# A change to a kernel

A Trainium2 kernel in Tile. Each change is traced through the code before it is run; then its result is given, and at the end why.

## The inputs

From the reference program:

~~~python
D_MODEL = 1024
BATCH = 1
SEQ = 512
DEPTH = 1
CHUNK = 64
EPS = 1e-6
D_CONV = D_MODEL
CONV_K = 31
SSM_EXPAND = 2
D_INNER = SSM_EXPAND * D_MODEL
SSM_HEADDIM = 64
SSM_HEADS = D_INNER // SSM_HEADDIM
SSM_GROUPS = 4
SSM_HPG = SSM_HEADS // SSM_GROUPS
SSM_STATE = 128
SSM_CONV_K = 4
N_BRANCHES = 2
IN_GLU = 2 * D_CONV
IN_Z = D_INNER
IN_XBC = D_INNER + 2 * SSM_GROUPS * SSM_STATE
IN_DT = SSM_HEADS
IN_GATE = N_BRANCHES * D_MODEL
D_IN_PROJ = IN_GLU + IN_Z + IN_XBC + IN_DT + IN_GATE
MOE_GROUPS = 8
MOE_EXPERTS_PER_GROUP = 8
N_EXPERTS = MOE_GROUPS * MOE_EXPERTS_PER_GROUP
MOE_TOP_K = 2
D_FF_EXPERT = D_MODEL // 2
MOE_BLOCK = 128
DEPTH_2 = 2
HEAD_DIM = 64
SB_HEADS = 8
SB_WIDTH = SB_HEADS * HEAD_DIM
NSA_HEADS = 8
NSA_KV_HEADS = 2
NSA_GROUP = NSA_HEADS // NSA_KV_HEADS
NSA_WIDTH = NSA_HEADS * HEAD_DIM
NSA_KV_WIDTH = NSA_KV_HEADS * HEAD_DIM
NSA_BRANCHES = 3
CMP_LEN = 32
CMP_STRIDE = 16
CMP_HIDDEN = 256
SEL_BLOCK = 64
SEL_TOP_N = 8
WINDOW = 512
def setup_inputs(seed=0):
    out = dict(first_inputs(seed))
    for name, value in second_inputs(seed + 1).items():
        if name != "x":
            out[name + "_2"] = value
    return out
def setup_inputs(seed=0):
    import zlib
    import numpy as np
    out = dict(_drawn_inputs(seed))
    spreads = {}
    factors = {'b_ada': 2.82,
     'norm1_g': 8.0,
     'cv_dw_b': 8.0,
     'cv_ln_g': 8.0,
     'cv_ln_b': 8.0,
     'ssm_conv_b': 8.0,
     'd_skip': 16.03,
     'ssm_norm_g': 8.0,
     'norm2_g': 6.066,
     'b_grp': 8.0,
     'b_er': 8.0,
     'norm_g_2': 5.763,
     'q_norm_g_2': 8.0,
     'k_norm_g_2': 8.0,
     'cmp_pe_2': 3.986,
     'cmp_b1_2': 8.0}
    for name, (base, spread) in spreads.items():
        noise = np.random.default_rng([zlib.crc32(name.encode()), seed]).standard_normal(out[name].shape)
        drawn = base * np.exp(spread * noise) if base else spread * noise
        out[name] = jnp.asarray(drawn.astype(out[name].dtype))
    for name, factor in factors.items():
        out[name] = (out[name] * factor).astype(out[name].dtype)
    return out
~~~

## The kernel

This version passes the check below. Parts that the changes do not touch are left out, as marked.

~~~python
import math
from contextlib import nullcontext
import numpy as np
import concourse.bass as bass
import concourse.tile as tile
from concourse import mybir
F32 = mybir.dt.float32
R32 = mybir.dt.float32r
I32 = mybir.dt.int32
AF = mybir.ActivationFunctionType
ALU = mybir.AluOpType
AX = mybir.AxisListType
PSUM = bass.MemoryType.PSUM
P = 128
T = 512
NT = T // P
D = 1024
KD = D // P
# ... lines 19 to 24 left out
DLAST = (4,7,11)
FI = 1
AHEAD = 3
RAW = 10
WHM = (1,4)
NPE = 1
SLOTS = 21
# ... lines 32 to 41 stand in the diff
    return ap[idx].to_broadcast(shape[:pos] + [n] + shape[pos:])
class Kernel:
    def __init__(self, tc, I, out):
        self.tc, self.nc, self.I, self.out = tc, tc.nc, I, out
        self.rawn = 2048
    def f(self, name="f", dt=F32, shape=None):
        return self.sp.tile(shape or [P, 512], dt, tag="s", name=name)
    def wload(self, src, kt, cols):
        raw = self.wr.tile([P, kt, cols], F32, tag="wraw", name="wraw")
        self.nc.sync.dma_start(raw, src.rearrange("(k p) c -> p k c", p=P))
        return raw
    def wsplit(self, src):
        parts, n = [], min(src.shape[1], 512 // src.shape[2])
        for k0 in range(0, src.shape[1], n):
            v = src[:, k0:k0 + n]
            hi, lo = (self.wh.tile(list(v.shape), R32, tag="w" + n, name="w" + n) for n in ("hi", "lo"))
# ... lines 58 to 62 left out
    def behind(self, i):
        return self.tc.issue_after(self.first[i]) if self.first else nullcontext()
    def split_to(self, hi, lo, src, scale=1.0):
        nc = self.nc
        nc.scalar.activation(hi, src, AF.Copy, scale=scale)
        if scale == 1.0:
            nc.vector.tensor_sub(lo, src, hi.bitcast(F32))
        else:
            nc.vector.scalar_tensor_tensor(lo, src, scale, hi.bitcast(F32), op0=ALU.mult, op1=ALU.subtract)
    def split(self, src, scale=1.0, name="sp"):
        hi = self.f(name + "h", R32, list(src.shape))
        lo = self.f(name + "l", R32, list(src.shape))
        self.split_to(hi, lo, src, scale)
# ... lines 76 to 78 left out
        mm(ps, lh, rh, start=start, stop=False)
        mm(ps, lh, rl, start=False, stop=False)
        mm(ps, ll, rh, start=False, stop=stop)
    def mm_ps(self, shape=None, name="mm"):
        return self.pm.tile(shape or [P, 512], F32, tag="mm", name=name)
    def aux_ps(self, shape=None, name="ax"):
        return self.pa.tile(shape or [P, 512], F32, tag="ax", name=name)
    def proj_fm(self, src, xh, xl, kt, ncols):
        step = self.rawn // kt
        for c0 in range(0, ncols, step):
            cs = min(step, ncols - c0)
            raw = self.wload(src[:, c0:c0 + cs], kt, cs)
            for m0 in range(0, cs, P):
                w = self.wsplit(raw[:, :, m0:m0 + P])
                ps = self.mm_ps()
# ... lines 94 to 96 left out
    def proj_tm(self, src, xh, xl, kt, cols, pss=None):
        pss = pss or [self.mm_ps([P, cols]) for _ in range(NT)]
# ... lines 99 to 106 left out
    def cols_of(self, rows):
        return self.cols_load(rows)(self.aux_ps)
    def cols_load(self, rows):
        nc, n = self.nc, 0
        st = self.f("rows", shape=[P, P])
        at = []
        for r in rows:
            k = r.shape[0]
            self.dq.dma_start(st[n:n + k], r)
# ... lines 116 to 118 left out
        def done(ps):
            ps = ps([P, P])
            nc.tensor.transpose(ps[:, :n], st[:n], self.ident[:n, :n])
            t = self.mp.tile([P, n], F32, name=f"cols{self.ncols}")
# ... lines 123 to 126 left out
    def row_bc(self, src, n, name, pool=None):
        t = pool.tile([P, n], F32, tag="s", name=name) if pool else self.mp.tile([P, n], F32, name=name)
        self.dq.dma_start(t, bass.AP(tensor=src.tensor, offset=src.offset, ap=[[0, P], [1, n]]))
        return t
    def rstd(self, ss, n, scale, name):
        nc = self.nc
        nc.vector.tensor_scalar(ss, ss, scale, EPS, op0=ALU.mult, op1=ALU.add)
# ... lines 134 to 154 left out
    def tile(self, tag, name, dt=F32, shape=None):
        return self.sp.tile(shape or [P, 512], dt, tag=tag, name=name, bufs=TAGS[tag])
    def mixer_in(self):
        nc, I = self.nc, self.I
        h = [self.tile("p", "x") for _ in range(2 * NT)]
        st = self.f("c8", shape=[KD, P])
        nc.scalar.dma_start(st, I["c"].rearrange("o (k p) -> (o k) p", p=P))
# ... lines 162 to 165 left out
        ps = self.aux_ps([P, KD])
        nc.tensor.transpose(ps, st, self.ident[:KD, :KD])
        cc = self.mp.tile([P, KD], F32, name="cc")
        cth = self.f("cth", shape=[P, KD])
        nc.scalar.activation(cth, ps, AF.Tanh, scale=0.5)
        nc.vector.tensor_scalar(cth, cth, 1.0, 0.5, op0=ALU.add, op1=ALU.mult)
        nc.vector.tensor_mul(cc, cth, ps)
        ss = self.mp.tile([P, NT], F32, name="ss1")
        half = self.mp.tile([P, NT, 2], F32, name="ssh")
# ... lines 175 to 178 left out
        nc.vector.tensor_add(ss, half[:, :, 0], half[:, :, 1])
        nc.vector.tensor_scalar(ss, ss, 1.0 / D, EPS, op0=ALU.mult, op1=ALU.add)
        nc.gpsimd.tensor_tensor(ss, ss, self.mhalf[:, :NT], op=ALU.pow)
        xn = []
        for j in range(NT):
            for q in range(2):
                xn.append(self.tile("p", "xn"))
# ... lines 186 to 192 stand in the diff
        g1c, self.dwb, self.lng, self.lnb, self.scb, self.sng = self.cols_of(
            [v8(n) for n in ("norm1_g", "cv_dw_b", "cv_ln_g", "cv_ln_b", "ssm_conv_b", "ssm_norm_g")])
        (self.scw,) = self.cols_of([I["ssm_conv_w"][0].rearrange("k (t p) -> (k t) p", p=P)])
        dw = I["cv_dw_w"][0].rearrange("k (t p) -> (k t) p", p=P)
        dwa, dwb = [self.cols_of([dw[124 * i:124 * (i + 1)]])[0] for i in range(2)]
        self.dwh = self.mp.tile([P, 248], F32, name="dwh")
        nc.gpsimd.tensor_scalar(self.dwh[:, :124], dwa, 0.5, None, op0=ALU.mult)
        nc.gpsimd.tensor_scalar(self.dwh[:, 124:], dwb, 0.5, None, op0=ALU.mult)
        bsh, bsc = self.cols_of([I["b_ada"][0, i * D:(i + 1) * D].rearrange("(k p) -> k p", p=P) for i in range(2)])
        nc.vector.scalar_tensor_tensor(bsc, bsc, 1.0, g1c, op0=ALU.add, op1=ALU.mult)
        pc = [self.aux_ps([P, 8]) for _ in range(2)]
        for part in (0, 2, 1, 3):
# ... lines 205 to 210 left out
            for k in range(KD):
                raw = self.tile("l", "wada")
                loads.append(nc.sync.dma_start(raw, I["w_ada"][0][k * P:(k + 1) * P, part * 512:(part + 1) * 512]))
                if k < NPE:
                    column(raw, cc[:, k:k + 1], part < 2 and k == 0, False)
                elif k == NPE:
                    nc.vector.tensor_scalar(acc, raw, cc[:, k:k + 1], None, op0=ALU.mult)
# ... lines 218 to 224 stand in the diff
        nh, nl = [], []
        for k in range(KD):
            if k % 4 == 0:
                h = slice(k, k + 4)
                nc.vector.tensor_add(sh1[:, h], pc[k // 4][:, 0:4], bsh[:, h])
                nc.vector.tensor_mul(sc1[:, h], pc[k // 4][:, 4:8], g1c[:, h])
                nc.vector.tensor_add(sc1[:, h], sc1[:, h], bsc[:, h])
            ps = pst[k]
            t = self.f("n1t")
            if k % 2:
                nc.vector.tensor_scalar(t, ps, sc1[:, k:k + 1], sh1[:, k:k + 1], op0=ALU.mult, op1=ALU.add)
            else:
                nc.scalar.activation(t, ps, AF.Identity, scale=sc1[:, k:k + 1], bias=sh1[:, k:k + 1])
            a = self.n1p.tile([P, T], R32, name=f"n1h{k}")
            b = self.n1p.tile([P, T], R32, name=f"n1l{k}")
            nc.scalar.activation(a, t, AF.Copy)
# ... lines 241 to 248 stand in the diff
        nc, I = self.nc, self.I
        s = slice(part * 512, (part + 1) * 512)
        acc = []
        def step(k):
            raw = self.tile("w", "wada")
            with self.tc.issue_after(self.last_ada.ins):
                nc.sync.dma_start(raw, I["w_ada"][0][k * P:(k + 1) * P, s])
            if k == 0:
# ... lines 257 to 259 left out
                nc.scalar.activation(acc[0], raw, AF.Copy, scale=cc[:, 0:1])
                nc.gpsimd.tensor_tensor(acc[0][0:1], acc[0][0:1], b, op=ALU.add)
            else:
                nc.scalar.activation(raw, raw, AF.Copy, scale=cc[:, k:k + 1])
                nc.gpsimd.tensor_tensor(acc[0], acc[0], raw, op=ALU.add)
        def last():
            ps = self.aux_ps()
# ... lines 267 to 270 left out
        return [lambda k=k: step(k) for k in range(KD)] + [last]
    def steps_of(self, W, nh, nl):
        nc, I = self.nc, self.I
# ... lines 274 to 276 left out
        a_row = self.mp.tile([P, 32], F32, name="a_row")
# ... lines 278 to 282 left out
        pt = self.aux_ps()
# ... lines 284 to 287 left out
        ts = self.f("dts", shape=[64, T])
        nc.scalar.copy(ts, pt[:64])
        i2 = self.mp.tile([64, 32], F32, name="i2")
        nc.vector.tensor_add(i2, self.ident[:64, 0:32], self.ident[:64, 32:64])
        pdt = self.aux_ps([P, NT, 32])
        for j in range(NT):
            nc.tensor.matmul(pdt[:, j], ts[:, j * P:(j + 1) * P], i2, start=True, stop=True)
        dt = self.mp.tile([P, NT, 32], F32, name="dt")
# ... lines 296 to 308 left out
        ad = self.mp.tile([P, NT, 32], F32, name="ad")
        nc.vector.tensor_tensor(ad, dt, bc(a_row, 1, NT), op=ALU.mult)
        self.adh = self.mp.tile([P, NT, 32], R32, name="adh")
        self.adl = self.mp.tile([P, NT, 32], R32, name="adl")
        self.split_to(self.adh, self.adl, ad)
        pcs = self.aux_ps([P, 3, NT * 32])
        for i, m in enumerate((self.upi, self.los, self.ones)):
            nc.tensor.matmul(pcs[:, i], m, ad.rearrange("p a b -> p (a b)"), start=True, stop=True)
        self.dec = self.mp.tile([P, 3, NT, 32], F32, name="dec")
        nc.scalar.activation(self.dec.rearrange("p i a b -> p i (a b)"), pcs, AF.Exp)
        self.dth = self.mp.tile([P, NT, 32], F32, name="dth")
        nc.vector.tensor_scalar(self.dth, dt, 0.5, None, op0=ALU.mult)
        nc.vector.tensor_scalar(dsk, dsk, 0.5, None, op0=ALU.mult)
        self.dsk = dsk
    def conv4(self, ps, ct, tag):
        nc, scw = self.nc, self.scw
# ... lines 325 to 338 stand in the diff
        fm = lambda a, b: self.proj_fm(W[:, a:b], nh, nl, KD, b - a)
        G["x"] = []
        for m, ps in fm(4096 + 512 * g, 4096 + 512 * (g + 1)):
            G["x"].append(self.conv4(ps, 4 * g + m, "p"))
            yield
        for n, at in (("b", 16), ("c", 20)):
            for _, ps in fm(4096 + P * (at + g), 4096 + P * (at + g + 1)):
# ... lines 346 to 350 left out
        for u in range(2):
            c = 2048 + 512 * g + 256 * u
            pss = [self.mm_ps([P, 2, 256]) for _ in range(2)]
            for k0 in range(0, KD, 4):
# ... lines 355 to 364 left out
                if k0:
                    for j in range(NT):
                        z = self.f("z", shape=[P, 256])
                        o = pss[j // 2][:, j % 2]
                        nc.scalar.activation(z, o, AF.Tanh, scale=0.5)
# ... lines 370 to 372 left out
    def ssd(self, g, ci, G):
# ... lines 374 to 383 left out
        px = self.aux_ps()
        for m in range(4):
            nc.tensor.transpose(px[:, m * P:(m + 1) * P], G["x"][m][:, t], self.ident)
        pb = self.aux_ps([P, 3, P])
# ... lines 388 to 391 left out
        cbm = self.qp.tile([P, P], F32, tag="q", name="cbm")
# ... lines 393 to 400 left out
        if ci < NT - 1:
            bt = self.qp.tile([P, 2, P], R32, tag="bt", name="bt")
# ... lines 403 to 407 left out
        if ci < NT - 1:
            pst = self.aux_ps()
            self.mm3(pst, bt[:, 0], bt[:, 1], xdh, xdl, True, True)
            st = self.tile("st", "st")
            if prev is None:
                nc.scalar.copy(st, pst)
            else:
                nc.gpsimd.tensor_tensor(v3(st), v3(prev[0]), hb(self.dec[:, 2, ci, hs]), op=ALU.mult)
                nc.vector.tensor_tensor(st, st, pst, op=ALU.add)
            sh, sl = self.tile("sh", "sth", R32), self.tile("sh", "stl", R32)
            self.split_to(sh, sl, st)
            G["prev"] = (st, sh, sl)
        Gs = []
        for u in range(2):
            hu = slice(8 * g + 4 * u, 8 * g + 4 * u + 4)
            pg = self.aux_ps([P, 4, P])
# ... lines 424 to 436 left out
        if prev is not None:
            po = self.aux_ps()
# ... lines 439 to 442 left out
        pyd = self.aux_ps()
# ... lines 444 to 449 left out
        sq = self.qp.tile([P, 1], F32, tag="q1", name="sq")
# ... lines 451 to 454 left out
        nc.scalar.activation(ysk, ysk, AF.Copy, scale=sq)
        yield
        pt = self.aux_ps([P, 4, P])
# ... lines 458 to 463 left out
    def mixer(self):
        nc, I = self.nc, self.I
        W = I["w_in"][0]
        cc, nh, nl, last = self.mixer_in()
        groups = [{} for _ in range(4)]
        with self.tc.issue_after(last.ins):
            for _ in self.group_in(0, W, nh, nl, groups[0]):
                if len(groups[0]["x"]) == 4 and "b" not in groups[0]:
                    self.steps_of(W, nh, nl)
        vecs, pool = [], []
# ... lines 474 to 494 stand in the diff
            for (m, psa), (_, psb) in zip(pa, pb):
                th = self.f("uth")
                nc.scalar.activation(th, psb, AF.Tanh, scale=0.5)
                u = self.tile("c", "upad", shape=[P, T + 30])
                nc.gpsimd.memset(u[:, 0:30], 0.0)
                nc.vector.scalar_tensor_tensor(u[:, 30:], th, 1.0, psa, op0=ALU.add, op1=ALU.mult)
                conv31(m, u)
                yield
        def gates():
            for m, ps in self.proj_fm(W[:, 7200:9248], nh, nl, KD, 2 * D):
                th = self.f("gth")
                nc.scalar.activation(th, ps, AF.Tanh, scale=0.5)
                nc.scalar.dma_start(self.gd[m], th)
# ... lines 508 to 510 left out
        for part in range(4, 12):
            pool.extend(self.ada_late(part, cc))
# ... lines 513 to 519 left out
        def fill(fills, n, v, p):
            for _ in range(n):
                if fills:
                    next(fills.pop(0))
                for i, (lst, c) in enumerate(((vecs, v), (pool, p))):
# ... lines 525 to 547 left out
        for lst in (vecs, pool):
            while lst:
                lst.pop(0)()
    def mixer_out(self):
        nc, I = self.nc, self.I
# ... lines 553 to 555 left out
        for g in range(4):
            for m in range(4):
                b, a = ((self.yp, self.yq)[g // 2].tile([P, T], R32, tag="y", name="y" + n) for n in "lh")
# ... lines 559 to 562 left out
                nc.scalar.activation(a, v, AF.Copy, scale=c)
# ... lines 564 to 567 left out
        def ssm_out():
            for ms in ((0, 1, 2), (3, 4, 5), (6, 7)):
                pss = [self.mm_ps() for _ in ms]
# ... lines 571 to 576 left out
                for m, ps in zip(ms, pss):
                    th = self.tile("mx", "gs")
                    with self.tc.issue_after(behind.ins):
                        nc.sync.dma_start(th, self.gd[8 + m])
                    nc.vector.scalar_tensor_tensor(th, th, 1.0, ps, op0=ALU.add, op1=ALU.mult)
                    mix.append(th)
# ... lines 583 to 586 left out
        ucv = []
        for m in range(KD):
            ucv.append(self.tile("u", "ucv2"))
            with self.tc.issue_after(behind.ins):
                self.behind_ucv = nc.sync.dma_start(ucv[m], self.ud[m])
        pmu = self.aux_ps()
        mm(pmu, self.ones, self.usum, start=True, stop=True)
        sq = self.f("lnq")
        for m in range(KD):
            nc.vector.scalar_tensor_tensor(ucv[m], pmu, -1.0 / D, ucv[m], op0=ALU.mult, op1=ALU.add)
            if m == 0:
                nc.scalar.activation(sq, ucv[m], AF.Square)
            else:
                t = self.f("lnt")
                nc.scalar.activation(t, ucv[m], AF.Square)
                nc.gpsimd.tensor_add(sq, sq, t)
        pvar = self.aux_ps()
        mm(pvar, self.ones, sq, start=True, stop=True)
        rs = self.f("lnr")
        nc.scalar.activation(rs, pvar, AF.Sqrt, scale=1.0 / D, bias=self.epsc)
        nc.vector.reciprocal(rs, rs)
        uh, ul = [], []
        for m in range(KD):
            u = ucv[m]
            nc.vector.tensor_mul(u, u, rs)
            nc.scalar.activation(u, u, AF.Identity, scale=self.lng[:, m:m + 1], bias=self.lnb[:, m:m + 1])
            th = self.f("uth")
            nc.scalar.activation(th, u, AF.Tanh, scale=0.5)
            nc.vector.scalar_tensor_tensor(u, th, 1.0, u, op0=ALU.add, op1=ALU.mult)
# ... lines 616 to 622 left out
        for m, ps in self.proj_fm(I["w_cv_out"][0], uh, ul, KD, D):
            th = self.f("gc")
            nc.sync.dma_start(th, self.gd[m])
            nc.vector.scalar_tensor_tensor(th, th, 1.0, ps, op0=ALU.add, op1=ALU.mult)
            nc.gpsimd.tensor_add(th, mix[m], th)
            a, b = (self.yp.tile([P, T], R32, tag="y", name="mx" + n) for n in "hl")
            self.split_to(a, b, th, 0.5)
# ... lines 630 to 632 left out
    def mix_out(self, mh, ml):
        nc, I = self.nc, self.I
# ... lines 635 to 640 left out
        g1 = [self.row_bc(self.modd[q], 512, "g1", self.sp) for q in range(2)]
# ... lines 642 to 645 left out
        def residual(j, q, ps, eng):
            t, h = self.f("mo"), self.acc[:, j, half(q)]
            nc.vector.tensor_tensor(t, ps, g1[q], op=ALU.mult)
            eng.tensor_add(h, h, t)
            junk = self.f("junk")
            nc.scalar.activation(junk, h, AF.Square, accum_out=sq[:, j, q:q + 1])
        def turn(j, q):
            ps = self.aux_ps([P, 4, P])
            for k in range(4):
                nc.tensor.transpose(ps[:, k], self.acc[:, j, q * 512 + k * P:q * 512 + (k + 1) * P], self.ident)
            turned[j, q] = self.f("hT", shape=[P, 4, P])
            nc.scalar.copy(turned[j, q], ps)
# ... lines 658 to 662 left out
        def scaled(j):
# ... lines 664 to 666 left out
            nc.vector.scalar_tensor_tensor(self.lg[:, j], pl[:, j], rj, bias, op0=ALU.mult, op1=ALU.add)
        def rows(j):
            a = self.np_.tile([P, KD, P], R32, name=f"n2h{j}")
            b = self.np_.tile([P, KD, P], R32, name=f"n2l{j}")
            for q in range(2):
# ... lines 672 to 674 left out
                else:
                    nc.scalar.activation(t, self.acc[:, j, half(q)], AF.Copy, scale=r[:, j:j + 1])
                    nc.gpsimd.tensor_mul(t, t, sc[q])
                nc.gpsimd.tensor_add(t, t, sh[q])
# ... lines 679 to 686 left out
        wr = self.tp.tile([P, KD, 72], F32, name="wrt")
        nc.scalar.dma_start(wr[:, :, 0:8], I["w_grp"][0].rearrange("(k p) e -> p k e", p=P))
        nc.scalar.dma_start(wr[:, :, 8:72], I["w_er"][0].rearrange("(k p) e -> p k e", p=P))
# ... lines 690 to 692 left out
        sh, sc = [], []
        for q in range(2):
            sh.append(self.row_bc(self.modd[2 + q], 512, "sh2", self.sp))
            sc.append(self.row_bc(self.modd[4 + q], 512, "sc2", self.sp))
            g = self.row_bc(I["norm2_g"][:, half(q)], 512, "n2g", self.sp)
# ... lines 698 to 712 left out
        pss = self.proj_tm(W[:, half(0)], mh, ml, KD, 512, [self.aux_ps() for _ in range(NT)])
        ca, cb, cc, cd, cg = cols(self.mm_ps)
        pb = self.mm_ps([1, 72])
        for k in range(KD):
            mm(pb, (ca, cb)[k // 4][:, k % 4:k % 4 + 1], wr[:, k], start=k == 0, stop=False)
# ... lines 718 to 720 left out
        pb = self.mm_ps([P, 72])
        mm(pb, self.ones[0:1, :], brow, start=True, stop=True)
        bias = self.mt([P, 72], "bias")
        nc.scalar.copy(bias, pb)
# ... lines 725 to 728 left out
        nc.vector.tensor_tensor(wr2, wr, bc(scc, 2, 72), op=ALU.mult)
        for j, ps in enumerate(pss):
            residual(j, 0, ps, nc.gpsimd)
        wt = []
        for k0 in range(0, KD, 2):
            raw = self.wload(W[k0 * P:(k0 + 2) * P, half(1)], 2, 512)
            for k in range(2):
                wt.append([self.yq.tile([P, 512], R32, tag="y", name="wm" + n) for n in "hl"])
                self.split_to(*wt[-1], raw[:, k])
        turned, pl = {}, self.aux_ps([P, NT, 72])
        steps = [([], [(0, 0), (1, 0)]), ([(0, 0), (1, 0)], [(2, 0), (3, 0), (0, 1)]),
                 ([(2, 0), (3, 0), (0, 1)], [(1, 1)]), ([(1, 1)], [(2, 1)]), ([(2, 1)], [(3, 1)]), ([(3, 1)], [])]
        for j, (now, ahead) in enumerate(steps):
            if j < NT:
                t = slice(j * P, (j + 1) * P)
                ps = self.mm_ps()
# ... lines 745 to 751 left out
            for a in ahead:
                turn(*a)
# ... lines 754 to 765 left out
    def router(self):
# ... lines 767 to 771 left out
        mx = self.mt([P, NT], "mx")
# ... lines 773 to 780 left out
        V.tensor_reduce(mx, lg[:, :, 0:8], axis=AX.X, op=ALU.max)
        V.tensor_tensor(e8, lg[:, :, 0:8], bc(mx, 2, 8), op=ALU.subtract)
# ... lines 783 to 789 left out
        V.tensor_reduce(mx, el, axis=AX.X, op=ALU.max)
        V.tensor_tensor(el, el, bc(mx, 2, 8), op=ALU.subtract)
# ... lines 792 to 805 left out
        pr = self.aux_ps([P, NT + 1, 64])
# ... lines 807 to 846 left out
    def slot_weights(self):
# ... lines 848 to 855 left out
        w_ps = self.pc.tile([P, T], F32, tag="pcomb", name="pcomb")[:, :32]
# ... lines 857 to 864 left out
    def select(self, first, n, sg):
# ... lines 866 to 868 left out
        if not hasattr(first, "shape"):
            nc.vector.tensor_scalar(io, self.io[:, :n * P], float(first), None, op0=ALU.add)
        else:
            nc.vector.tensor_scalar(io, self.io[:, :n * P], first, None, op0=ALU.add)
# ... lines 873 to 882 left out
        ps = self.pg.tile([P, per, n, P], F32, tag="pgat", name="pgat")
# ... lines 884 to 892 left out
    def spread(self, oh, i, later, loop):
        nc = self.nc
        pS = self.pc.tile([P, T], F32, tag="pcomb", name="pcomb")
        for j in range(NT):
            nc.tensor.transpose(pS[:, j * P:(j + 1) * P], oh.bitcast(F32)[:, j, i], self.ident)
        S = self.op.tile([P, T], R32, tag="S", name="S", bufs=4 if loop is None else 1)
        later(1, lambda: nc.scalar.activation(S, pS, AF.Copy))
        return S
    def eload(self, src, kind, c, raw=None):
        nc = self.nc
        shape = [P, 1, D] if kind == 2 else [P, 2, 512]
        if raw is None:
# ... lines 905 to 909 left out
            raw = self.wr.tile(shape, F32, tag=tag, name="wraw", bufs=RAW - LOADED if tag == "wraw" else 1)
# ... lines 911 to 915 left out
    def chunks(self, src, kind, x, out, post, loaded=()):
        st, parts, loaded = {}, {}, list(loaded)
# ... lines 918 to 922 left out
        def step(c):
            nc = self.nc
            if c == 0:
                st["ps"] = out()
            hi, lo = parts.pop(c)
            for i in range(2):
                if kind == 2:
                    a, ps, w, first = x(c), st["ps"][i], lambda t: t[:, 0, i * 512:(i + 1) * 512], c == 0
                    stop = c == 3
                else:
                    a, ps, w, first = x(2 * c + i), st["ps"], lambda t: t[:, i], c == 0 and i == 0
                    stop = c == 3 and i == 1
                if lo is None:
                    nc.tensor.matmul(ps, a.bitcast(F32), w(hi), start=first, stop=stop)
                else:
                    nc.tensor.matmul(ps, a, w(hi), start=first, stop=False)
                    nc.tensor.matmul(ps, a, w(lo), start=False, stop=stop)
            if c == 3:
                post(st["ps"])
        return [(lambda c=c: prep(c), lambda c=c: step(c)) for c in range(4)]
    def esplit(self, src, i):
        nc = self.nc
        hi, lo = (self.wh.tile(list(src.shape), R32, tag="w" + n, name="w" + n) for n in ("hi", "lo"))
# ... lines 946 to 951 left out
    def expert(self, e, xT, w1, w3, w2, later, ys, then=None, loaded=((), (), ())):
        nc = self.nc
        mm = nc.tensor.matmul
        st = {"hs": []}
        def hs(w, ps):
            t = self.ep.tile([P, 4, P], F32, tag="hs", name="hs", bufs=3)
            nc.scalar.copy(t, ps.rearrange("s (p k) -> s k p", k=4))
            st["hs"].append(t)
        def turn(w):
            if w == 0:
                st["pt"] = self.pt.tile([P, 2, 4, 64], F32, tag="pht", name="pht")
            for k in range(4):
                mm(st["pt"][:, w, k], st["hs"][w][:, k], self.II, start=w == 0 and k == 0, stop=True, skip_group_check=True)
        def act():
            st["t"] = self.ep.tile([P, 4, 64], F32, tag="silu", name="silu")
            nc.scalar.activation(st["t"], st["pt"][:, 0], AF.Silu)
        def gate():
            nc.vector.tensor_tensor(st["t"], st["t"], st["pt"][:, 1], op=ALU.mult)
        def part(i):
            if i == 0:
                st["hT"] = self.ep.tile([P, 4, 2, 64], R32, tag="hT", name="hT")
                nc.scalar.activation(st["hT"][:, :, 0], st["t"], AF.Copy)
            else:
                nc.vector.tensor_sub(st["hT"][:, :, 1], st["t"], st["hT"][:, :, 0].bitcast(F32))
        own, oth = slice(64 * e, 64 * e + 64), slice(64 - 64 * e, P - 64 * e)
        def fin(py, q):
            st["tmp", q] = self.ep.tile([P, 512], F32, tag="ytmp", name="ytmp")
            nc.scalar.copy(st["tmp", q][own], py[q][oth])
        def fin2(py, q):
            nc.vector.tensor_tensor(ys[own, q * 512:(q + 1) * 512], st["tmp", q][own], py[q][own], op=ALU.add)
            if q == 1 and then:
                later(1, then)
        def after3(ps):
            later(1, lambda: hs(1, ps))
            later(2, lambda: turn(1))
# ... lines 987 to 990 left out
        def after1(ps):
            later(1, lambda: hs(0, ps))
            later(2, lambda: turn(0))
# ... lines 994 to 999 left out
        x2 = lambda k: st["hT"][:, k].rearrange("p h s -> p (h s)")
        first = self.chunks(w1, 1, x13, ph, after1, loaded[0]) + self.chunks(w3, 1, x13, ph, after3, loaded[1])
        py = lambda: [self.py.tile([P, 512], F32, tag="py", name="py") for _ in range(2)]
        return first, self.chunks(w2, 2, x2, py, after2, loaded[2])
    def weigh(self, ys, wcol, later):
        nc = self.nc
        yh = self.yp.tile([P, D], R32, tag="yh", name="yh", bufs=1 if self.nload is None else 2)
        yl = self.yp.tile([P, D], R32, tag="yl", name="yl", bufs=1 if self.nload is None else 2)
        nc.vector.tensor_mul(ys, ys, self.g2)
        def hi():
            nc.scalar.activation(yh, ys, AF.Copy, scale=wcol)
# ... lines 1011 to 1017 left out
        ps = self.pc.tile([P, T], F32, tag="pcomb", name="pcomb")
# ... lines 1019 to 1029 left out
            raw = self.wr.tile([P, 2, 512], F32, tag=f"wraw{i}", name="wraw", bufs=1)
            self.loaded.setdefault(e, ([], [], []))[w].append(self.eload((w1, w3, w2)[w][e], 1, c, raw))
    def experts(self):
        nc, I = self.nc, self.I
# ... lines 1034 to 1062 left out
        def choose(pr, n, gap, first=None, sg=None, SG=1, GG=1):
# ... lines 1064 to 1072 left out
            def turn(i):
                S[pr + i] = self.spread(oh, i, later, sg)
# ... lines 1075 to 1092 left out
        with self.tc.For_i(0, trips, 1):
# ... lines 1094 to 1140 left out
            for e, ev in enumerate(evs):
                then = (lambda: finished(32, ys, wc)) if e else None
                first, second = self.expert(e, sel[32], dyn(w1, ev), dyn(w3, ev), dyn(w2, ev), later, ys, then)
# ... lines 1144 to 1156 left out
        for pr in range(32):
# ... lines 1158 to 1163 left out
            for e in range(2):
                x = 2 * pr + e
                then = (lambda pr=pr, ys=ys: finished(pr, ys, self.wslot[:, pr:pr + 1])) if e else None
                first, second = self.expert(e, sel[pr], w1[x], w3[x], w2[x], later, ys, then,
# ... lines 1168 to 1178 left out
    def finish1(self):
        nc, I = self.nc, self.I
# ... lines 1181 to 1192 left out
        for j in range(NT):
            for q in range(2):
                junk = self.f("junk")
                last = nc.scalar.activation(junk, xs[j, q], AF.Square, accum_out=sq[:, 1, j, q:q + 1])
# ... lines 1197 to 1202 left out
        self.first = [last.ins, root.ins]
        nc.vector.tensor_mul(rc, v[:, 0], v[:, 1])
        return xs, v[:, 0], rc
    def rotary(self):
# ... lines 1207 to 1223 left out
        pm = tp.tile([32, 1], F32, name="posm")
        nc.vector.tensor_reduce(pm, pcf, axis=AX.X, op=ALU.add)
# ... lines 1226 to 1275 left out
    def gate2(self, ps, name):
        th = self.f(name)
        self.nc.scalar.activation(th, ps, AF.Tanh, scale=0.5)
        self.nc.vector.scalar_tensor_tensor(th, th, 1.0, ps, op0=ALU.add, op1=ALU.mult)
        return th
    def at_ps(self, shape=None, name="at"):
        return self.pa.tile(shape or [P, 512], F32, tag="at", name=name)
    def banks(self, which):
        return [(self.mm_ps if which == 0 and j < 2 else self.at_ps)() for j in range(NT)]
    def hybrid_in(self, L, x, scales):
        nc, I = self.nc, self.I
# ... lines 1287 to 1292 left out
        def gain(src, shape, scale, name):
# ... lines 1294 to 1296 left out
            if scale != 1.0:
                nc.vector.tensor_scalar(r, r, scale, None, op0=ALU.mult)
# ... lines 1299 to 1313 left out
        for q in range(2):
# ... lines 1315 to 1319 left out
            for k in range(4 * q, 4 * q + 4):
                ps = (self.at_ps, self.mm_ps)[k % 2]([P, 512])
                for j in range(NT):
                    nc.tensor.transpose(ps[:, j * P:(j + 1) * P], xn[j][:, (k % 4) * P:(k % 4 + 1) * P], self.ident)
                a = self.hp.tile([P, T], R32, name=f"hh{k}")
                b = self.hp.tile([P, T], R32, name=f"hl{k}")
                nc.scalar.activation(a, ps, AF.Copy, scale=ng[:, k:k + 1])
# ... lines 1327 to 1338 left out
    def hybrid(self, L, x, scales=None):
        nc, I = self.nc, self.I
# ... lines 1341 to 1352 left out
        out_ps = lambda shape=[P, T]: self.po.tile(shape, F32, tag="o", name="o")
        kd = self.np_.tile([P, 2, 2, T], R32, name="kd")
        kl = self.np_.tile([P, 2, 2, T], R32, name="kl")
        with self.behind(1):
            nc.gpsimd.memset(kl[64:P].bitcast(F32), 0.0)
        qs = self.np_.tile([P, 8, T], R32, name="qs")
# ... lines 1359 to 1400 left out
        ps = self.mm_ps([24, T])
        for k in range(KD):
            self.mm3(ps, *w[k], hh[k], hl[k], k == 0, k == KD - 1)
        gt = self.f("ngt", shape=[24, T])
        tanh = nc.scalar.activation(gt, ps, AF.Tanh, scale=0.5)
# ... lines 1406 to 1412 left out
        for ps in tm(1024, 1536, 1):
# ... lines 1414 to 1420 left out
        at = [0, 512, 1024, 896]
# ... lines 1422 to 1428 left out
        def values(o, w, v, start):
            for i in range(NT):
                c = slice(at[i], at[i] + T - P * i)
# ... lines 1432 to 1439 left out
        def stick(h, q, k):
            r = slice(64 * (h % 2), 64 * (h % 2) + 64)
            z, zi = three()
            for i in (1, 3, 2, 0):
                n = T - P * i
# ... lines 1445 to 1451 left out
            sp = two("sp")
            for p, c in pieces:
                nc.scalar.activation(u[:, c], z[p], AF.Abs)
                nc.scalar.activation(u[:, c], u[:, c], AF.Exp, scale=-1.0)
                nc.scalar.activation(u[:, c], u[:, c], AF.Ln, bias=1.0)
                nc.vector.scalar_tensor_tensor(u[:, c], z[p], 0.0, u[:, c], op0=ALU.max, op1=ALU.add)
                nc.gpsimd.tensor_scalar(sp[0][:, c], u[:, c], 1.0, 0.0, op0=ALU.mult, op1=ALU.add)
                nc.vector.tensor_sub(sp[1][:, c], u[:, c], sp[0].bitcast(F32)[:, c])
            yield
            for i in (3, 2, 1, 0):
                for i2 in range(NT - 1, i - 1, -1):
                    n = T - P * i2
                    for a in range(2):
                        mm(zi(i, P * (i2 - i), n), self.nones if i2 > i else self.nlo, sp[a][:, at[i2]:at[i2] + n],
# ... lines 1466 to 1468 left out
            for p, c in pieces:
                last[0] = nc.scalar.activation(u[:, c], z[p], AF.Exp)
# ... lines 1471 to 1479 left out
        last = [None]
# ... lines 1481 to 1486 left out
        def keep(gen, d):
            _, ps = next(gen)
            t = self.f("raw")
            nc.scalar.activation(t, ps, AF.Exp, scale=-1.0)
            nc.scalar.activation(t, t, AF.Ln, bias=1.0)
            nc.scalar.activation(t, t, AF.Exp, scale=-1.0)
# ... lines 1493 to 1496 left out
        def comp(j):
            if j == 0:
                cT.extend([self.k("cT", [P, T], R32) for _ in range(2)] for _ in range(2))
            self.compressed(j, qs, kc, gate, cT, self.mm_ps)
        fill = {}
        for kind, f in (("q", queries), ("z", lambda m: keep(fz, self.ud[m])), ("c", comp)):
# ... lines 1503 to 1520 left out
        def tanh2x(t, z):
            with self.tc.issue_after(last[0].ins):
                nc.scalar.activation(t, z, AF.Tanh, scale=0.5)
# ... lines 1524 to 1527 left out
        def za(m):
            t = self.f("zt")
            nc.sync.dma_start(t, self.ud[m])
# ... lines 1531 to 1550 left out
        def scores(h, b):
            g = h // 4
            sm = self.qp.tile([P, NT], F32, tag="q1", name="dsm")
            p = one("dp")
            for js in ((3,), (2, 0), (1,)):
                bank = self.at_ps()
                for j in js:
# ... lines 1558 to 1563 left out
                    m = self.qp.tile([P, 1], F32, tag="q1", name="dm")
                    nc.vector.tensor_reduce(m, ps, axis=AX.X, op=ALU.max, negate=True)
                    nc.scalar.activation(p[:, poff[j]:poff[j] + n], ps, AF.Exp, bias=m, accum_out=sm[:, j:j + 1])
# ... lines 1567 to 1609 left out
        for m, pu in up:
            th, mg = self.f("gate"), self.f("mga")
            nc.sync.dma_start(th, self.gd[m])
            nc.sync.dma_start(mg, self.gd[8 + m])
            nc.vector.scalar_tensor_tensor(th, th, 1.0, pu, op0=ALU.add, op1=ALU.mult)
            nc.gpsimd.tensor_add(th, th, mg)
            a, b = self.split(th, 0.5, "mg")
# ... lines 1617 to 1628 left out
        for j, ps in enumerate(self.proj_tm(Wo[:, :512], mh, ml, KD, 512, self.banks(0))):
            done(j, 0, ps)
        wt = []
        for k0 in range(0, KD, 2):
            raw = self.wload(Wo[k0 * P:(k0 + 2) * P, 512:], 2, 512)
            for k in range(2):
                wt.append([self.hp.tile([P, T], R32, name=f"h{n}{k0 + k}") for n in "hl"])
# ... lines 1636 to 1643 left out
    def compress(self, L, proj, tab, cb1, pet, cw2):
        nc, I = self.nc, self.I
        mm = nc.tensor.matmul
        xps, hids = [], []
        for s, (_, ps) in enumerate(proj):
            X = self.bp.tile([P, 2, T], F32, tag="b", name="cmpX", bufs=2)
            for g in range(2):
                r = slice(64 * g, 64 * g + 64)
                nc.scalar.copy(X[0:64, g], ps[r])
                nc.vector.tensor_copy(X[64:P, g, 0:T - 1], ps[r, 1:])
# ... lines 1654 to 1656 left out
            xp = [self.bp.tile([P, 8, 2, 62], R32, tag="p", name="cmpxp", bufs=4) for _ in range(2)]
            for q in range(2):
                v = xs[:, 8 * q:8 * q + 8].rearrange("p i g c -> p i (g c)")
                self.split_to(xp[q][:, :, 0], xp[q][:, :, 1], v)
            xps.append(xp)
        yield
        for s, xp in enumerate(xps):
            ph = self.at_ps([P, 256], "cmph")
            for i0 in range(0, 16, 4):
                w = self.wsplit(self.wload(I["cmp_w1_2"][L, s][i0 * P:(i0 + 4) * P], 4, 256))
                for i in range(4):
                    xi = xp[i0 // 8][:, i0 % 8 + i].rearrange("p a c -> p (a c)")
# ... lines 1669 to 1680 left out
        for s, hs in enumerate(hids):
# ... lines 1682 to 1686 left out
            for f in range(2):
                t = small(P, 62)
                nc.vector.tensor_scalar(t, p2[:, f], cb1[:, 2 * s + f:2 * s + f + 1], 0.5, op0=ALU.add, op1=ALU.mult)
                th = small(P, 62)
                tanh = nc.scalar.activation(th, t, AF.Tanh)
                nc.vector.scalar_tensor_tensor(t, th, 1.0, t, op0=ALU.add, op1=ALU.mult)
# ... lines 1693 to 1696 left out
            if s == 0:
# ... lines 1698 to 1701 left out
                sp = small(31, 2, 3, 64).rearrange("c (g a d) -> c g a d", g=2, a=3)
                nc.scalar.activation(sp[:, :, 0:2].bitcast(R32), bc(t, 2, 2), AF.Copy)
                nc.vector.tensor_sub(sp[:, :, 2].bitcast(R32), t, sp[:, :, 0])
# ... lines 1705 to 1707 left out
                for g in range(2):
                    nc.tensor.transpose(pt[:, g, :31], sp[:, g, 0:2].rearrange("t a d -> t (a d)"), self.ident[:31, :31])
                    nc.tensor.transpose(pt[0:64, 2 + g, :31], sp[:, g, 2], self.ident[:31, :31])
# ... lines 1711 to 1724 left out
    def compressed(self, j, qs, kc, gate, cT, bank):
# ... lines 1726 to 1728 left out
        ps = bank([P, 8, 32])
# ... lines 1730 to 1733 left out
        m = self.qp.tile([P, 8], F32, tag="q1", name="cm")
# ... lines 1735 to 1749 left out
    def pool(self, name, bufs, **kw):
        return self.tc.tile_pool(name=name, bufs=bufs, reuse_waits="tile", **kw)
# ... lines 1752 to 1778 left out
def build(tc, I, out):
    K = Kernel(tc, I, out)
    nc = tc.nc
    K.dq = nc.scalar
    K.first = None
    pool = lambda name, bufs, **kw: tc.tile_pool(name=name, bufs=bufs, reuse_waits="tile", **kw)
    opened = lambda name, bufs, **kw: tc.alloc_tile_pool(name=name, bufs=bufs, reuse_waits="tile", **kw)
    ps = dict(space=PSUM)
    with pool("cp", 1) as K.cp, tc.tile_pool(name="dp", bufs=1, space=bass.MemoryType.DRAM) as dp:
        K.modd = [dp.tile([1, 512], F32, name=f"mod{i}") for i in range(8)]
        K.xd = [dp.tile([T, D], F32, name=f"xd{i}") for i in range(2)]
        K.ud = [dp.tile([P, T], F32, name=f"ud{i}") for i in range(KD)]
        K.epsc = K.cp.tile([P, 1], F32, name="epsc")
        nc.vector.memset(K.epsc, EPS)
        K.setup()
# ... lines 1794 to 1807 stand in the diff
                K.rp, K.np_ = rp, np_
                with pool("sp3", 14) as K.sp, pool("tp", 1) as K.tp:
                    K.mix_out(mh, ml)
                K.rawn = 2048
        with pool("mw", RAW) as K.wr:
            K.ahead()
            steps = K.experts()
            with pool("op", 1) as op:
# ... lines 1816 to 1818 left out
                for n in range(2):
                    with pool("ypm", 2) as K.yp, pool("whm", WHM[n]) as K.wh, pool("ep", 2) as K.ep, \
# ... lines 1821 to 1827 left out
def second(K, pool, ps, ac):
    with pool("wh2", 7) as K.wh, pool("rc", 1) as K.rc, pool("hp", 1) as K.hp, pool("wr2", 3) as K.wr, pool("lp2", 1) as K.lp, pool("mp2", 1) as K.mp, \
            pool("np2", 1) as K.np_, pool("qp2", 12) as K.qp, pool("sl", SLOTS) as K.sp, \
            pool("pm2", 2, **ps) as K.pm, pool("pa2", 5, **ps) as K.pa, pool("po", 1, **ps) as K.po:
# ... lines 1832 to 1834 left out
        K.aux_ps, K.rawn = K.at_ps, 1024
        K.dq, K.dx = K.nc.sync, K.nc.sync
# ... lines 1837 to 1840 left out
        with pool("bp", 5) as K.bp:
            for L in range(2):
                K.ncols = 100 * (L + 1)
                x = K.hybrid(L, x, scales[L])
                K.first = None
# ... lines 1846 to 1868 left out
~~~

## The check

Each version is built for the chip and then run in the instruction-level simulator with its race detector on. The run must end, and the outputs must be finite and agree with the reference within bounds. A version can fail by a data race, a semaphore race, a deadlock, NaN or inf, wrong values, a read of memory that it has not written, or a refusal by the build. The simulator fills memory that was never written with NaN and refuses most reads of bytes that still belong to an earlier tile. Tile gives a tile its slot at its first write; tiles of one tag take their slots in the order in which the code first writes them, while other ready work may be reordered; a deadlock over slots is found when the kernel is built.

## Change 1, to the kernel above

~~~diff
--- before.py
+++ after.py
@@ -32,10 +32,9 @@
 FILL = dict(z=[4,5,6,7],q=[0,1,2,3],c=[3,4,5,6])
 G3 = (3,10)
 SPR = 4
-CVP = ()
 VP = 4
 PP = 2
-TAGS = {"p": 16, "z": 3, "l": 12, "m": 7, "y": 3, "st": 2, "sh": 6, "c": 4, "w": 3, "s": 6, "u": 18, "mx": 8}
+TAGS = {"p": 16, "z": 3, "l": 12, "m": 7, "y": 3, "st": 2, "sh": 6, "c": 3, "v": 1, "w": 3, "s": 6, "u": 18, "mx": 8}
 def bc(ap, pos, n):
     shape = list(ap.shape)
     idx = tuple([slice(None)] * pos + [None])
@@ -186,7 +185,7 @@
                 nc.scalar.activation(xn[-1], h[2 * j + q], AF.Copy, scale=ss[:, j:j + 1])
         pst = []
         def turn(k):
-            pst.append((self.aux_ps if 3 <= k < 6 else self.mm_ps)())
+            pst.append((self.aux_ps if 3 <= k < 5 else self.mm_ps)())
             for j in range(NT):
                 nc.tensor.transpose(pst[k][:, j * P:(j + 1) * P], xn[2 * j + k // 4][:, (k % 4) * P:(k % 4 + 1) * P], self.ident)
         v8 = lambda n: I[n][0].rearrange("(k p) -> k p", p=P)
@@ -218,7 +217,7 @@
                 else:
                     nc.vector.scalar_tensor_tensor(acc, raw, cc[:, k:k + 1], acc, op0=ALU.mult, op1=ALU.add)
             column(acc, self.ones[:, 0:1], False, part > 1)
-        for k in range(6):
+        for k in range(5):
             turn(k)
         sh1 = self.mp.tile([P, KD], F32, name="sh1")
         sc1 = self.mp.tile([P, KD], F32, name="sc1")
@@ -241,8 +240,8 @@
             nc.vector.tensor_sub(b, t, a.bitcast(F32))
             nh.append(a)
             nl.append(b)
-            if k < 2:
-                turn(6 + k)
+            if k < 3:
+                turn(5 + k)
         self.last_ada = loads[-1]
         return cc, nh, nl, loads[5]
     def ada_late(self, part, cc):
@@ -325,14 +324,13 @@
         xp = self.f("xpad", shape=[P, T + 3])
         nc.gpsimd.memset(xp[:, 0:3], 0.0)
         nc.scalar.copy(xp[:, 3:], ps)
+        nc.scalar.activation(ps, ps, AF.Identity, scale=scw[:, 72 + ct:73 + ct], bias=self.scb[:, ct:ct + 1])
+        for k in range(3):
+            nc.vector.scalar_tensor_tensor(ps, xp[:, k:k + T], scw[:, 24 * k + ct:24 * k + ct + 1], ps,
+                                           op0=ALU.mult, op1=ALU.add)
         y = self.tile(tag, "c4") if tag else self.f("c4")
-        nc.scalar.activation(y, ps, AF.Identity, scale=scw[:, 72 + ct:73 + ct], bias=self.scb[:, ct:ct + 1])
-        for k in range(3):
-            nc.vector.scalar_tensor_tensor(y, xp[:, k:k + T], scw[:, 24 * k + ct:24 * k + ct + 1], y,
-                                           op0=ALU.mult, op1=ALU.add)
-        th = self.f("c4t")
-        nc.scalar.activation(th, y, AF.Tanh, scale=0.5)
-        nc.vector.scalar_tensor_tensor(y, th, 1.0, y, op0=ALU.add, op1=ALU.mult)
+        nc.scalar.activation(y, ps, AF.Tanh, scale=0.5)
+        nc.vector.scalar_tensor_tensor(y, y, 1.0, ps, op0=ALU.add, op1=ALU.mult)
         return y
     def group_in(self, g, W, nh, nl, G):
         nc = self.nc
@@ -474,21 +472,23 @@
         self.usum = self.mp.tile([P, T], F32, name="usum")
         def conv31(m, u):
             st = []
-            eng, vec = (nc.gpsimd, pool) if m in CVP else (nc.vector, vecs)
             def first():
-                st.append(self.tile("c", "ucv"))
+                st.append(self.pv.tile([P, T], F32, tag="ucv", name="ucvp"))
                 nc.scalar.activation(st[0], u[:, 30:], AF.Identity, scale=self.dwh[:, 240 + m:241 + m], bias=self.dwb[:, m:m + 1])
-            vec.append(first)
-            for k in range(30):
-                vec.append(lambda k=k: eng.scalar_tensor_tensor(
-                    st[0], u[:, k:k + T], self.dwh[:, 8 * k + m:8 * k + m + 1], st[0], op0=ALU.mult, op1=ALU.add))
+            vecs.append(first)
+            def tap(k):
+                if k == 29:
+                    st.append(self.tile("v", "ucv"))
+                nc.vector.scalar_tensor_tensor(st[-1], u[:, k:k + T], self.dwh[:, 8 * k + m:8 * k + m + 1], st[0],
+                                               op0=ALU.mult, op1=ALU.add)
+            vecs.extend(lambda k=k: tap(k) for k in range(30))
             def last():
                 if m == 0:
-                    nc.gpsimd.tensor_copy(self.usum, st[0])
+                    nc.gpsimd.tensor_copy(self.usum, st[1])
                 else:
-                    nc.gpsimd.tensor_add(self.usum, self.usum, st[0])
-                nc.sync.dma_start(self.ud[m], st[0])
-            vec.append(last)
+                    nc.gpsimd.tensor_add(self.usum, self.usum, st[1])
+                nc.sync.dma_start(self.ud[m], st[1])
+            vecs.append(last)
         def glu():
             pa = self.proj_fm(W[:, 0:1024], nh, nl, KD, 1024)
             pb = self.proj_fm(W[:, 1024:2048], nh, nl, KD, 1024)
@@ -1794,14 +1794,14 @@
         K.zd = [[dp.tile([P, T], F32, name=f"zd{i}{j}") for j in range(NT)] for i in range(4)]
         K.yd = [dp.tile([P, 4, T], F32, name=f"yd{i}") for i in range(4)]
         K.gd = [dp.tile([P, T], F32, name=f"gd{i}") for i in range(2 * KD)]
-        with pool("wh", 4) as K.wh, pool("wr", 4) as K.wr, pool("mp", 1) as K.mp, \
-                pool("pm", 3, **ps) as K.pm, pool("pa", 5, **ps) as K.pa:
-            with pool("n1p", 1) as K.n1p, pool("sp", TAGS["s"]) as K.sp, pool("qp", 4) as K.qp:
+        with pool("wh", 4) as K.wh, pool("wr", 4) as K.wr, pool("mp", 1) as K.mp:
+            with pool("n1p", 1) as K.n1p, pool("sp", TAGS["s"]) as K.sp, pool("qp", 4) as K.qp, \
+                    pool("pm", 3, **ps) as K.pm, pool("pa", 4, **ps) as K.pa, pool("pv", 1, **ps) as K.pv:
                 K.rawn = 1024
                 K.mixer()
             ac = opened("ac", 1, side="right")
             K.acc = ac.tile([P, NT, D], F32, name="acc")
-            with pool("yq", 16) as K.yq, pool("yp", 16) as K.yp:
+            with pool("yq", 16) as K.yq, pool("yp", 16) as K.yp, pool("pm", 3, **ps) as K.pm, pool("pa", 5, **ps) as K.pa:
                 with pool("sp2", 6) as K.sp:
                     mh, ml = K.mixer_out()
                 rp, np_ = opened("rp", 1, side="right"), opened("np", 1, side="right")
~~~

### Trace

1. The diff, in order.
 - `CVP` goes. Tag "c" drops from 4 to 3 slots and a tag "v" with 1 slot appears.
 - `turn`: aux banks serve k=3,4 instead of 3,4,5. Five turns come before the loop and three inside it.
 - `conv4`: the sum is formed in place in the PSUM tile `ps`. `y` first holds the tanh, and the tile `c4t` goes.
 - `conv31`: the accumulator is a PSUM tile in pool `pv`. Tap 29 writes the SBUF tile "v", which `last` reads.
 - `build`: `pm`/`pa` move inward as 3+4 banks plus `pv` 1 for the mixer, and 3+5 for the mixer_out/mix_out part.

2. PSUM space. A [P, 512] F32 tile is 2048 bytes, one bank. The mixer has 3+4+1 = 8 banks and the later scope 3+5 = 8. The two scopes are siblings: the first `with` ends before `ac = opened(...)`. Both fit.

3. SBUF space. Tag "c" is sized by `upad`, (512+30)*4 = 2168 bytes. Before it took four such slots; now it takes three plus one 2048-byte slot. `c4t` shared tag "s", whose count stays 6. The total does not grow.

4. Does any user of `aux_ps` or `mm_ps` fall between the scopes? `mixer()` runs inside the first. `mixer_out()` and `mix_out(mh, ml)` are both nested under the `with` that opens yq, yp, pm and pa. Only `ac.tile` lies between, in SBUF. `rp` and `np_` are SBUF pools on the right side, so they do not cross the PSUM pools' closing order. `mix_out` asks for four aux tiles in `proj_tm`, and still has five there.

5. Do the turns starve aux? `pc` holds two aux slots and stays live until `pc[1]` is read at k=4. Turns 3 and 4 take the other two: 2+2 = 4. Turns 0, 1, 2 take the three mm slots. In the loop at k=0, `pst[0]` is read into `t`, then turn(5) takes that mm slot. At k=1 turn(6) takes `pst[1]`'s, and at k=2 turn(7) takes `pst[2]`'s. Each read needs `sc1`/`sh1`, from `pc[0]` for k<4, and a slot of tag "s" for `t`. Indices: pst has length 5 before the loop, turn(5) appends index 5, and turn(7) appends index 7 before k=7 reads it. No circular wait arises.

6. Does `xn` live long enough for later turns? turn(5..7) read `xn[2*j + 1]`, tag "p", which has 16 slots for 8 `x` and 8 `xn`. The later `c4` tiles of tag "p" wait for these releases, and the transposes do not depend on them. Closed.

7. `conv4`, operand legality. ScalarE reads `ps` and writes `ps` in F32, a 4-byte write that the Trainium skill's PSUM page allows. Each tap has `xp` in SBUF as in0 and `ps` as in1, one PSUM tensor input. The final `scalar_tensor_tensor(y, y, 1.0, ps)` has one as well. GpSimd touches only `xp[:, 0:3]`, which is SBUF.

8. `conv4`, values and order. `nc.scalar.copy(xp[:, 3:], ps)` comes before the in-place Identity, so xp keeps the raw projection. That write-after-read is tracked on the tile. Taps 0, 1, 2 read xp columns 0:512, 1:513, 2:514, all written. Then y = tanh(0.5s), and y = (y+1)*s, the former formula with the roles of storage exchanged. Identity and taps have the same coefficients.

9. `conv4`, slots. `ps` is now released after the last multiply. Before, its release already waited for `y`'s slot, since the Identity wrote `y` from `ps`. xp likewise was held through the taps. No new resource stands between `ps` and its release, so the three mm slots gain no circular wait, only time.

10. Written bits. An ACT or DVE write leaves them alone. The next owner in `mm3` begins with `start=True`, and the transposes in `turn` overwrite. The bank of `pv` is written first by an activation over all 512 columns, then read, so no unwritten word is met.

11. `conv31`, run by hand for m=0. `first` appends `st[0]` (ucvp) and writes it. k=0: `st[-1]` is `st[0]`, in place. k=15: same. k=29: the "v" tile is appended before the call's arguments are evaluated, so out = `st[1]`, in1 = `st[0]`. u[:, 29:541] lies within 542 columns. `last` copies `st[1]` with GpSimd and stores it by DMA, both from SBUF, so the ban on PSUM for GpSimd and DMA is met. Each `st` belongs to its own call. The list still gets 1+30+1 = 32 entries, as before, so the pacing counts are unchanged.

12. Can the one `pv` slot block? The entries stand in `vecs` in m order, and the printed drain uses `pop(0)`. ucvp of m=1 waits for tap 29 of m=0, listed earlier. The "v" slot of m=1 at tap 29 waits for the copy into usum and the store of m=0, listed in `last` before it. Neither depends on a later tile. At m=7 the same holds.

13. Tag "c" with 3 slots. `upad` of m=3 waits for tap 29 of m=0. Could that tap depend on upad 3? It needs `u` of 0, which already has its slot, ucvp and "v", and takes no new slot of tag "c". Meanwhile `psa` and `uth` of m=3 hold one mm slot and one "s" slot, and no tap uses mm or "s". Formerly ucv shared this tag; now that link is gone, so the graph is looser here.

14. Aux with 4 slots in `ssd`. The order is px, pb, pst, pg, pg, po, pyd, pt. The second pg waits until one of px, pb, pst and the first pg is released, and po, pyd and pt likewise each need one of the aux tiles then held to be released. pst is read by `st`, which needs the previous state and `self.dec`. The readers of px and pb are mostly in left-out lines, though `cbm` and the xdh/xdl operands come before pst in code order. A late px reader tied to a later tile could make a cycle; the printed lines show none. In `steps_of`, pt, pdt and pcs pass one after another. `ada_late`'s `last` takes one more slot at a time.

15. Bank conflicts. In `pv`, ACT writes, then DVE reads and writes the same bank, each depending on the previous through `st[0]`. Tile orders same-bank pairs within a tensor, and two tiles live at the same time have different banks. Reopening `pm`/`pa` over the former `pv` bank waits on the old tiles' releases. The DVE inputs all begin at partition 0.

16. Weighing. No certain fault was met. The riskiest new access is tap 29, reading PSUM `st[0]` and writing `st[1]`, closed by the append before the call and by `last` using `st[1]`. The remaining doubt is the fourth aux slot in `ssd`, whose readers are partly left out. The forecast is a pass.

Verdict before the run: it passes the check (chance of passing: 80 in 100).

### Result

The version passed the check. It also gave the right result on a Trainium2 chip.

## Why change 1 passed

A near version deadlocked:

~~~text
DeadlockException: Deadlock detected!
Tile ucvp_4345 (needed by I-4346, InstActivation from kernel.py::477) is waiting for a slot of tag 'ucv' of pool 'pv' (bufs=1); all of that tag's slots are held by ucvp_3549.
Tile ucv_4206 (needed by I-4207, InstTensorScalarPtr from kernel.py::482) is waiting for a slot of tag 'c' of pool 'sp' (bufs=4); all of that tag's slots are held by upad_2589, upad_3062, upad_3770, upad_3990.
Tile whi_6506 (needed by I-6508, InstActivation from kernel.py::58) is waiting for a slot of tag 'whi' (without tag= or offset=, a tile's tag is its name) of pool 'wh' (bufs=4); all of that tag's slots are held by whi_6434, whi_6452, whi_6470, whi_6488.
[cut]
~~~

From that version to this one:

~~~diff
--- before.py
+++ after.py
@@ -35,5 +35,5 @@
 VP = 4
 PP = 2
-TAGS = {"p": 16, "z": 3, "l": 12, "m": 7, "y": 3, "st": 2, "sh": 6, "c": 4, "w": 3, "s": 6, "u": 18, "mx": 8}
+TAGS = {"p": 16, "z": 3, "l": 12, "m": 7, "y": 3, "st": 2, "sh": 6, "c": 3, "v": 1, "w": 3, "s": 6, "u": 18, "mx": 8}
 def bc(ap, pos, n):
     shape = list(ap.shape)
@@ -479,5 +479,5 @@
             def tap(k):
                 if k == 29:
-                    st.append(self.tile("c", "ucv"))
+                    st.append(self.tile("v", "ucv"))
                 nc.vector.scalar_tensor_tensor(st[-1], u[:, k:k + T], self.dwh[:, 8 * k + m:8 * k + m + 1], st[0],
                                                op0=ALU.mult, op1=ALU.add)
~~~

The place most likely to break is tap 29, which takes a second tile while the accumulator and `u` are still held. In this version `st.append(self.tile("v", "ucv"))` draws from a tag of its own. Its single slot is freed by the previous m's copy or add into `usum` and by `nc.sync.dma_start(self.ud[m], st[1])`, both listed earlier. Tap 29 then frees its `u` and the one `pv` slot.

In the near version the line was `self.tile("c", "ucv")`, with four slots shared with `upad`. The message shows `ucv_4206` waiting while all four are held by `upad_2589`, `upad_3062`, `upad_3770` and `upad_3990`. An `upad` is free only after its own tap 29. The oldest is likely the one that this tap reads, since the message does not name the pair. `ucvp_4345` waits behind `ucvp_3549`, which that tap must read. The `whi_6506` wait likely follows from these.

The passing kernel also shared "c", but took `ucv` in `first` and accumulated in place, so tap 29 needed no slot.

The rule comes from the message and the code: a tile taken late must not need a slot whose holders are freed only by the instruction that writes it or by work that waits behind that instruction. The chip run shows a right result for this version. The near version gave no program.

The trace in hindsight. The forecast was right. Steps 12 and 13 decided it: "v" waits only for work listed before it, and the three "c" slots now hold only `upad`, each freed by its own tap 29, which takes nothing from "c". Step 13 names the cut link but not the cycle that it would have formed at tap 29; step 16 ranks that tap for its index rather than its slot. Step 12 rests partly on the left-out body of `fill`, and step 14 on left-out readers of `px` and `pb`. The pass settles that the build finds no cycle with four aux slots, and the chip run settles the result there.

To carry over. When an accumulator moves to PSUM and its SBUF output tile is first written only at the last tap, check that this tile's tag is not shared with inputs that only that tap frees.
